# A change to a kernel

A Trainium2 kernel in Tile. Each change is traced through the code before it is run; then its result is given, and at the end why.

## The inputs

From the reference program:

~~~python
D_MODEL = 1024
BATCH = 1
SEQ = 512
DEPTH = 1
HEAD_DIM = 64
NSA_HEADS = 6
NSA_KV_HEADS = 2
NSA_GROUP = NSA_HEADS // NSA_KV_HEADS
RWKV_HEADS = 4
MOBA_HEADS = 6
D_NSA = NSA_HEADS * HEAD_DIM
D_NSA_KV = NSA_KV_HEADS * HEAD_DIM
D_RWKV = RWKV_HEADS * HEAD_DIM
D_MOBA = MOBA_HEADS * HEAD_DIM
D_MIX = D_NSA + D_RWKV + D_MOBA
CMP_LEN = 32
CMP_STRIDE = 16
CMP_HIDDEN = 256
SLC_BLOCK = 64
SLC_TOPK = 16
WINDOW = 512
N_BRANCH = 3
RW_DECAY_LORA = 32
RW_AAA_LORA = 32
RW_GATE_LORA = 64
RW_DECAY_SCALE = 0.606531
RW_LN_EPS = 64e-5
MOBA_BLOCK = 256
MOBA_TOPK = 3
D_FF = 2816
CONV_WIDTH = 3
Q_CHUNK = 128
NORM_EPS = 1e-6
BIG = 1e9
N_IN_NSA = D_NSA + 6 * D_NSA_KV + NSA_HEADS * N_BRANCH
N_IN_RWKV = 3 * D_RWKV + RW_DECAY_LORA + RW_AAA_LORA + RW_GATE_LORA
N_IN_MOBA = 3 * D_MOBA
N_IN = N_IN_NSA + N_IN_RWKV + N_IN_MOBA
kernel_name = 'hymba_nsa_rwkv7_moba_convglu'
_first_inputs = setup_inputs
_narrow_inputs = setup_inputs
~~~

The reference program's inputs, by name, type and shape:

~~~text
x: float32 [1, 512, 1024]
attn_norm: float32 [1, 1024]
w_in: float32 [1, 1024, 3218]
nsa_cmp_pos: float32 [1, 2, 32, 64]
nsa_cmp_w1: float32 [1, 2, 2048, 256]
nsa_cmp_w2: float32 [1, 2, 256, 64]
nsa_out_gain: float32 [1, 384]
rw_mu: float32 [1, 896]
rw_w0: float32 [1, 256]
rw_w2: float32 [1, 32, 256]
rw_a0: float32 [1, 256]
rw_a2: float32 [1, 32, 256]
rw_g2: float32 [1, 64, 256]
rw_k_k: float32 [1, 256]
rw_k_a: float32 [1, 256]
rw_r_k: float32 [1, 4, 64]
rw_lnx_w: float32 [1, 256]
rw_lnx_b: float32 [1, 256]
moba_out_gain: float32 [1, 384]
w_out: float32 [1, 1024, 1024]
ffn_norm: float32 [1, 1024]
ffn_w_in: float32 [1, 1024, 5632]
ffn_conv_w: float32 [1, 3, 2816]
ffn_conv_b: float32 [1, 2816]
ffn_w_out: float32 [1, 2816, 1024]
final_norm: float32 [1024]
~~~

## The kernel

This version passes the check below. Parts that the changes do not touch are left out, as marked.

~~~python
from contextlib import ExitStack
import numpy as np
import concourse.bass as bass
import concourse.tile as tile
from concourse import mybir
from concourse._compat import with_exitstack
import concourse._compat as _compat
def _quiet(msg, *args, **kwargs):
    pass
_compat.warn_once_per_call_stack = _quiet
_compat.log.warn_once_per_call_stack = _quiet
try:
    bass.log.warn_once_per_call_stack = _quiet
# ... lines 14 to 19 stand in the diff
OP = mybir.AluOpType
AX = mybir.AxisListType
S, D, KT, NT = 512, 1024, 8, 4
FF, NJ = 2816, 22
CH, NCH = 64, 8
# ... lines 25 to 36 left out
NCOLS = _n
CST = {}
_n = 0
for _name, _w in (("ident", 128), ("cmask", 512), ("armask", 128), ("offmask", 64), ("i64", 64),
                  ("bones", 128), ("cadd", 128), ("cmul", 128)):
    CST[_name] = (_n, _w)
    _n += _w
# ... lines 44 to 50 stand in the diff
def hybrid_layer(ctx: ExitStack, tc: tile.TileContext, xT, cst, cols, lora, fgain, wA, wVn, wVm, cw1,
                 wO, wF, wG, out, dbg=None):
    nc = tc.nc
    act, dve, pool, pe, sp = nc.scalar, nc.vector, nc.gpsimd, nc.tensor, nc.sync
    sb = ctx.enter_context(tc.tile_pool(name="sb", bufs=1))
    ps = ctx.enter_context(tc.tile_pool(name="ps", bufs=1, space=bass.MemoryType.PSUM))
    dr = ctx.enter_context(tc.tile_pool(name="dr", bufs=2, space=bass.MemoryType.DRAM))
    def mark(label):
        MARKS.append((label, nc.cur_bb.bb.instructions[-1].name))
    def dump(name, ap):
        if dbg and name in dbg:
            sp.dma_start(dbg[name], ap)
    PB = {"mm": 2, "s": 2, "pt": 1, "ot": 1, "rw": 2}
    def bank(tag, name=None):
# ... lines 65 to 84 stand in the diff
    cstt = sb.tile([128, NCST], F32, name="cstt")
    lorat = sb.tile([128, 256], F32, name="lorat")
# ... lines 87 to 89 left out
    ident = con("ident")
    ones = sb.tile([128, 1], F32, name="ones")
    pool.memset(ones, 1.0)
    mhalf = sb.tile([128, 8], F32, name="mhalf")
    pool.memset(mhalf, -0.5)
    scanm = sb.tile([128, 512], F32, name="scanm")
    pool.memset(scanm, 1.0)
    pool.memset(scanm[:, 0:512:64], 0.0)
    omka = sb.tile([128, 2], F32, name="omka")
    rcol = sb.tile([128, 4], F32, name="rcol")
    wcnt = [0]
    def wunit(raw, w, dve_lo=True):
        hi = sb.tile([128, 512], F32R, name="whi", tag="whi", bufs=4)
        lo = sb.tile([128, 512], F32R, name="wlo", tag="wlo", bufs=4)
# ... lines 104 to 107 left out
    def wload(src, w=1024):
        raw = sb.tile([128, 1024], F32, name="wraw", tag="wraw", bufs=2)
        sp.dma_start(raw[:, :w], src)
        return raw
    def wtiles(src, n=8):
        raw = wload(src, n * 128)
        got = []
        for u in range(0, n, 4):
            m = min(4, n - u)
            hi, lo = wunit(raw[:, u * 128:(u + m) * 128], m * 128)
            for i in range(m):
                got.append((hi[:, i * 128:(i + 1) * 128], lo[:, i * 128:(i + 1) * 128]))
        return got
    def mm3(o, a, b, first, last):
        (ah, al), (bh, bl) = a, b
        pe.matmul(o, ah, bh, start=first, stop=False)
        pe.matmul(o, ah, bl, start=False, stop=False)
# ... lines 125 to 142 stand in the diff
        for t in range(NT):
            pe.matmul(p[:, t:t + 1], acc_t[:, t * 128:(t + 1) * 128], ones, start=True, stop=True)
        ms = sm("ms", 4)
        dve.tensor_scalar(ms, p[:, 0:4], 1.0 / D, EPS, op0=OP.mult, op1=OP.add)
        pool.tensor_tensor(rc, ms, mhalf[:, 0:4], op=OP.pow)
        pb = bank(tag, "rb")
        for t in range(NT):
            pe.matmul(pb[:, t * 128:(t + 1) * 128], rc[:, t:t + 1].to_broadcast([128, 128]), ident,
                      start=True, stop=True)
        rb = sb.tile([128, 512], F32, name="rstdb", tag="rstdb", bufs=1)
        act.copy(rb, pb)
        return rb
    def proj_fm(i):
        p = bank("mm")
        w = wtiles(wA[i])
        for k in range(KT):
            mm3(p, w[k], (xh[k], xl[k]), k == 0, k == KT - 1)
        return p
    rstd_box = [None]
    def consts_late():
# ... lines 163 to 179 stand in the diff
        ch = lambda t: t.rearrange("p (c t) -> p c t", c=NCH)
        rbank = lambda: bank("rw" if p == 0 else "s", "rw")
        mark(f'rwpre{p}')
# ... lines 183 to 205 stand in the diff
            pe.matmul(pss[:, 2 * t:2 * t + 2], sq[:, t * 128:(t + 1) * 128], con("bones")[:, 0:128:64],
                      start=True, stop=True)
# ... lines 208 to 211 left out
        prn = rbank()
        for t in range(NT):
# ... lines 214 to 241 stand in the diff
        mark(f'rwG{p}')
        G = t8("G", (128, 4, 2, 2, 2, CH))
        for c0 in (0, 2):
            pbs = rbank(), rbank()
            for cc in (c0, c0 + 1):
                for j, src in ((0, bb), (1, kb)):
                    o = ((cc - c0) * 2 + j) * 128
                    for par, cp in ((0, 0), (1, 1), (0, 1), (1, 0)):
                        (r0, r1), (q0, q1) = R64[par], R64[cp]
# ... lines 251 to 262 stand in the diff
        s1 = dr.tile([128, 4, 2, CH], F32, name="s1")
        sp.dma_start(s1, G[:, :, :, 0, 0, :])
        NB = sb.tile([64, 16, 16], F32, name="NB", tag="NB", bufs=1)
        for i in range(8):
# ... lines 267 to 272 stand in the diff
        for kk in range(15, 0, -1):
            w = 16 - kk
            tmp = sb.tile([64, 16, 16], F32, name="stmp", tag="stmp", bufs=1)
# ... lines 276 to 284 stand in the diff
            s2 = dr.tile([64, 16, 16], F32, name="s2")
            sp.dma_start(s2, src)
            for i in range(8):
                par, b = divmod(i, 4)
                r0 = par * 64 + 16 * b
                sp.dma_start(ch(dst)[r0:r0 + 16, :, 16 * b:16 * b + 16],
                             s2[i * 8:(i + 1) * 8].rearrange("c i j -> i c j"))
        def tok(src):
            pb = rbank()
            for cc in range(4):
                pe.transpose(pb[:, cc * 128:(cc + 1) * 128], src[:, cc * 128:(cc + 1) * 128], ident)
            return pb
        def tt_(lhs, rhs, n=64):
            outs = []
            per = 512 // (2 * n)
            for c0 in range(0, 4, per):
# ... lines 301 to 306 left out
                outs.append(pb)
            return outs
        mark(f'rwtok{p}')
        TM = t8("TM", (128, 4, 512))
        TA = TM[:, 0:2, :].rearrange("p a n -> p (a n)").rearrange("p (c h a t) -> p c h a t", c=4, h=2, a=2)
# ... lines 312 to 338 stand in the diff
            for cc in range(4):
                for cp, par in ((0, 0), (1, 1), (0, 1), (1, 0)):
# ... lines 341 to 345 left out
        for cp, pb in enumerate(tf_([(lambda cc, h: MU[:, cc, h, 0, :], lambda cc, h: bt[:, cc, h, :])])):
            dve.tensor_tensor(CP(ZT, cp), pb, con("i64")[:, None, :].to_broadcast([128, 4, CH]), op=OP.add)
        for cp, pb in enumerate(tf_([(lambda cc, h: bt[:, cc, h, :], lambda cc, h: MU[:, cc, h, 1, :]),
                                     (lambda cc, h: kt[:, cc, h, :], lambda cc, h: vt[:, cc, h, :])])):
            dve.tensor_tensor(CP(W0, cp), pb, b3(eC[:, cp:8:2], CH), op=OP.mult)
# ... lines 351 to 359 stand in the diff
            sn = ch(Sall)[:, c, :]
# ... lines 361 to 366 stand in the diff
                o = (cc * 2 + par) * 64
# ... lines 368 to 375 stand in the diff
                c = 2 * cc + cp
                if c:
                    (r0, r1), (q0, q1) = R64[par], R64[cp]
                    pe.matmul(pbs[par][q0:q1, cc * 64:(cc + 1) * 64], ch(rT)[r0:r1, c, :], St[c][r0:r1], start=True, stop=True)
        for par in range(2):
            pb = pbs[par][:, 0:256].rearrange("p (c x) -> p c x", c=4)
# ... lines 382 to 409 stand in the diff
        res = []
        for lo, hi in ((0, 64), (64, 128)):
            t = q2("qt", dt=F32R)
            act.copy(t[lo:hi], P[lo:hi])
            dve.tensor_tensor(t[64 - lo:128 - lo], P[lo:hi], t[lo:hi].bitcast(F32), op=OP.subtract)
            res.append(t)
        return res
    def evac_k(p):
        P = q2("P")
        dve.tensor_tensor(P, p, rstd_box[0], op=OP.mult)
        kl = q2("kl", dt=F32R)
        res = []
        for lo, hi in ((0, 64), (64, 128)):
            t = q2("kk", dt=F32R)
            act.copy(t[lo:hi], P[lo:hi])
            act.copy(t[64 - lo:128 - lo], P[lo:hi])
            dve.tensor_tensor(kl[lo:hi], P[lo:hi], t[lo:hi].bitcast(F32), op=OP.subtract)
            res.append((t, kl, lo))
        return res
    def proj_v(w_ap, width, nh, gates=None):
        wt = []
        for u in range(4):
            raw = wload(w_ap[:, 2 * u * width:2 * (u + 1) * width], 2 * width)
            for i in range(2):
                hi = q2("vwh", (128, width), F32R)
                lo = q2("vwl", (128, width), F32R)
                r_ = raw[:, i * width:(i + 1) * width]
                act.copy(hi, r_)
                dve.tensor_tensor(lo, r_, hi.bitcast(F32), op=OP.subtract)
                wt.append((hi, lo))
        vv = [q2("vv", (128, NT, 2, 64), F32R) for _ in range(nh)]
        for t in range(NT):
            p = bank("mm")
            for k in range(KT):
                a = (xh[k][:, t * 128:(t + 1) * 128], xl[k][:, t * 128:(t + 1) * 128])
                mm3(p[:, 0:width], a, wt[k], k == 0, k == KT - 1)
            if gates is not None:
                act.activation(gates[:, t, :], p[:, nh * 64:nh * 64 + 18], AF.Sigmoid, scale=rcol[:, t:t + 1])
            for h in range(nh):
                src = p[:, h * 64:(h + 1) * 64]
                act.activation(vv[h][:, t, 0, :], src, AF.Identity, scale=rcol[:, t:t + 1])
                dve.scalar_tensor_tensor(vv[h][:, t, 1, :], src, rcol[:, t:t + 1], vv[h][:, t, 0, :].bitcast(F32),
                                         op0=OP.mult, op1=OP.subtract)
        return vv
    def head(qt, kk, vv, OP_, par, sums):
        kh, kl, lo = kk
        hi = lo + 64
        pth = t8("pth", (128, 13, 128), F32R)
        ptl = t8("ptl", (128, 13, 128), F32R)
        for i in range(NT):
            n = (i + 1) * 128
            s_ = bank("s")
            qs = slice(i * 128, (i + 1) * 128)
            pe.matmul(s_[:, 0:n], qt[:, qs], kh[:, 0:n], start=True, stop=False)
            pe.matmul(s_[:, 0:n], qt[lo:hi, qs], kl[lo:hi, 0:n], start=False, stop=True)
            P = sb.tile([128, 512], F32, name="prob", tag="prob", bufs=3)
            m = sm("m", 1)
            dve.tensor_tensor_reduce(out=P[:, 0:n], in0=s_[:, 0:n], in1=con("cmask")[:, 512 - n:512], scale=1.0,
                                     scalar=3e38, op0=OP.add, op1=OP.min, accum_out=m)
            act.activation(P[:, 0:n], P[:, 0:n], AF.Exp, bias=m, scale=-1.0, accum_out=sums[:, i, par:par + 1])
            t_ = bank("pt")
            for b in range(i + 1):
                pe.transpose(t_[:, b * 128:(b + 1) * 128], P[:, b * 128:(b + 1) * 128], ident)
            src = t_[:, 0:n].rearrange("p (b q) -> p b q", q=128)
            act.copy(pth[:, i:i + 3 * i + 1:3, :], src)
            dve.tensor_tensor(ptl[:, i:i + 3 * i + 1:3, :], src, pth[:, i:i + 3 * i + 1:3, :].bitcast(F32), op=OP.subtract)
        o = bank("ot")
        for b in range(NT):
            w = vv[:, b].rearrange("p a d -> p (a d)")
# ... lines 479 to 485 stand in the diff
        o = bank(tag)
        for t in range(NT):
# ... lines 488 to 494 stand in the diff
        if r is not None:
            dve.tensor_tensor(ss, ss, r, op=OP.mult)
            dve.tensor_tensor(ss, ss, r, op=OP.mult)
        dve.tensor_scalar(ss, ss, 1.0 / 64, EPS, op0=OP.mult, op1=OP.add)
# ... lines 499 to 509 stand in the diff
    def compress(i_tile, kv):
        p = proj_fm(i_tile)
# ... lines 512 to 518 stand in the diff
            for g in range(2):
                lo, hi = g * 64, g * 64 + 64
                v = P[lo:hi, 16 * half:16 * half + 496].rearrange("p (n a) -> p a n", a=16)
                for par in range(2):
# ... lines 523 to 531 stand in the diff
            for v in range(2):
# ... lines 533 to 540 stand in the diff
        dve.tensor_tensor(hg, hd, hd, op=OP.mult)
# ... lines 542 to 545 left out
        pt_ = bank("ot")
        for t in range(2):
            pe.transpose(pt_[:, t * 64:(t + 1) * 64], hd[:, t * 128:(t + 1) * 128], ident[0:64, 0:64])
        hT = q2("hT", (128, 2, 64))
        act.mul(hT.rearrange("p a n -> p (a n)"), pt_[:, 0:128], 0.5)
        return hT
    def w2c(kv, t):
        o = COLS["w2"][0] + kv * 128 + t * 64
        return colt[:, o:o + 64]
    KC = sb.tile([128, 2, 2, 32], F32R, name="KC")
    Vbd = [sb.tile([64, 128], F32, name=f"Vbd{j}") for j in range(3)]
    def compress_k():
        hT = compress(T_KC, 0)
        p = bank("ot")
        for t in range(2):
            pe.matmul(p[0:64, 0:64], w2c(0, t), hT[:, t, :], start=t == 0, stop=t == 1)
        src = p[0:64, 0:64].rearrange("p (g n) -> p g n", g=2)
        act.copy(KC[0:64, :, 0, :], src)
        act.copy(KC[64:128, :, 0, :], src)
        for lo in (0, 64):
            dve.tensor_tensor(KC[lo:lo + 64, :, 1, :], src, KC[0:64, :, 0, :].bitcast(F32), op=OP.subtract)
    def compress_v():
        hT = compress(T_VC, 1)
        p = bank("ot")
        for a in range(2):
            for g in range(2):
                for t in range(2):
                    pe.matmul(p[a * 32:a * 32 + 32, g * 64:g * 64 + 64], hT[:, t, g * 32:g * 32 + 32], w2c(1, t),
                              start=t == 0, stop=t == 1)
        for j in range(3):
            pool.memset(Vbd[j], 0.0)
            for a in range(2):
                g = (2 * j + a) // 3
                act.copy(Vbd[j][a * 32:a * 32 + 32, a * 64:a * 64 + 64], p[a * 32:a * 32 + 32, g * 64:g * 64 + 64])
    def cmp_attention(qs, gates):
        PT = [q2("pct", (64, NT, 128)) for _ in range(3)]
        for i in range(NT):
            s_ = bank("s")
            for h in range(6):
# ... lines 585 to 591 stand in the diff
            m, z = sm("cm", 6), sm("cz", 6)
            dve.tensor_reduce(m, t, axis=AX.X, op=OP.min)
            dve.tensor_tensor(t, t, b3(m, 32), op=OP.subtract)
# ... lines 595 to 599 left out
            dve.tensor_tensor(z, z, gates[:, i, 0:18:3], op=OP.mult)
            dve.tensor_tensor(t, t, b3(z, 32), op=OP.mult)
            tp = bank("pt")
            for j in range(3):
                pe.transpose(tp[0:64, j * 128:(j + 1) * 128], t[:, 2 * j:2 * j + 2, :].rearrange("p h n -> p (h n)"), ident)
            for j in range(3):
# ... lines 606 to 641 stand in the diff
                head(qn[h], kk[h // 3], vn[(b - 1) * 2 + h // 3], OPt, par, sums)
            c = sm("coef", 8).rearrange("p (t h) -> p t h", h=2)
            dve.reciprocal(c, sums)
# ... lines 645 to 651 stand in the diff
        pool.tensor_tensor(ob[0], ob[0], ob[1], op=OP.add)
        oc = bank("ot")
        for i in range(NT):
            pe.matmul(oc[:, i * 128:(i + 1) * 128], PcT[j][:, i, :], Vbd[j], start=True, stop=True)
# ... lines 656 to 666 stand in the diff
        p = bank("mm")
        w = wtiles(wO[dm][:, k0 * 128:k1 * 128], k1 - k0)
        for k in range(k0, k1):
# ... lines 670 to 676 stand in the diff
            mark(f'moba{h}')
            head(mq[h], mk[h], mv[h], OPt, par, sums)
        r = sm("coef", 8)
        dve.reciprocal(r, sums.rearrange("p t h -> p (t h)"))
        oT[5 + j] = finish_pair(pair_tokens(OPt), col("moba_gain", j), r)
        dump(f"omoba{j}", oT[5 + j][0].bitcast(F32))
    x2 = []
    for dm in range(KT):
        mark(f'woutA{dm}')
        p = wout(dm, 0, 5)
        t, xr2 = q2("x2"), q2("xr2")
        sp.dma_start(xr2, xT[dm * 128:(dm + 1) * 128, :])
        dve.tensor_tensor(t, p, xr2, op=OP.add)
        x2.append(t)
    h2 = []
    acc2 = q2("acc2")
    for dm in range(KT):
# ... lines 694 to 700 left out
        if dm == 0:
            act.activation(acc2, x2[dm], AF.Square)
        else:
            sq = q2("sq2")
            act.activation(sq, x2[dm], AF.Square)
            dve.tensor_tensor(acc2, acc2, sq, op=OP.add)
        dump(f"x2_{dm}", x2[dm])
    acts = []
    rb2 = [None]
    def gate_up(j):
        mark(f'gu{j}')
        pu, pg = bank("s"), bank("mm")
        for s_, p in ((1, pg), (0, pu)):
            w = wtiles(wF[j, s_])
            for k in range(KT):
# ... lines 716 to 725 stand in the diff
        act.activation(c, c, AF.Silu)
        pool.tensor_tensor(c, c, rb2[0], op=OP.mult)
        dve.tensor_tensor(c, c, pu, op=OP.mult)
        if j < 8:
            if j % 2 == 0:
                acts8.append(t8("act8", (128, 4, 512), F32R))
# ... lines 732 to 738 stand in the diff
    acts8 = []
    ab = [bank("pt"), bank("ot"), bank("rw"), bank("rw")]
    def down(j, half, banks, w, tts=range(NT)):
        for t in tts:
            a = tuple(z[:, t * 128:(t + 1) * 128] for z in acts[j])
            mm3(banks[t], a, w, j == 0, j == NJ - 1)
    def w_down(j, half):
        raw = wload(wG[j][:, half * 512:(half + 1) * 512], 512)
        return wunit(raw[:, 0:512], 512)
    x2t = {}
    def x2_tokens():
        for half in range(2):
            for t in range(NT):
# ... lines 752 to 758 stand in the diff
    x2_tokens()
    for j in range(NJ):
        if j + 1 < NJ:
            gate_up(j + 1)
# ... lines 763 to 775 stand in the diff
    NR = 8
    ab2 = [bank("mm"), bank("mm"), bank("s"), bank("s")]
    for j in range(NJ - NR):
        mark(f'down2_{j}')
        down(j, 1, ab2, w_down(j, 1))
    mark('tail')
    wr = []
    for j in range(NJ - NR, NJ):
        raw = wload(wG[j][:, 512:1024], 512)
        hi, lo = xt("w2h"), xt("w2l")
        act.copy(hi, raw[:, 0:512])
        dve.tensor_tensor(lo, raw[:, 0:512], hi.bitcast(F32), op=OP.subtract)
        wr.append((hi, lo))
# ... lines 789 to 797 left out
        for half in range(2):
# ... lines 799 to 801 left out
def _constants():
    c = np.zeros((128, NCST), np.float32)
    p = np.arange(128)
    def put(name, a):
        o, w = CST[name]
        c[:, o:o + w] = a.reshape(128, w)
    put("ident", np.eye(128, dtype=np.float32))
    m = np.zeros((128, 512), np.float32)
    m[:, 384:] = np.where(np.arange(128)[None, :] > p[:, None], np.float32(BIGF), 0)
    put("cmask", m)
    s, t = (p % 64)[:, None], np.arange(64)[None, :]
    put("armask", np.stack([s < t, s <= t], 1).astype(np.float32))
    put("offmask", (s // 16 < t // 16).astype(np.float32))
    put("i64", (s == t).astype(np.float32))
    put("bones", (p[:, None] // 64 == p[None, :] // 64).astype(np.float32))
    n = np.arange(32)
    tok = np.arange(4)[None, :, None] * 128 + p[:, None, None]
    ok = (n * 16 + 31 <= tok) & (n < NCMP)
    put("cadd", np.where(ok, np.float32(0), np.float32(BIGF)))
    put("cmul", ok.astype(np.float32))
    return c
def _kt(w):
    k, n = w.shape
    return w.reshape(k // 128, 128, n).transpose(1, 0, 2)
def _layout(x, attn_norm, w_in, nsa_cmp_pos, nsa_cmp_w1, nsa_cmp_w2, nsa_out_gain, rw_mu, rw_w0, rw_w2, rw_a0,
            rw_a2, rw_g2, rw_k_k, rw_k_a, rw_r_k, rw_lnx_w, rw_lnx_b, moba_out_gain, w_out, ffn_norm, ffn_w_in,
            ffn_conv_w, ffn_conv_b, ffn_w_out, final_norm):
    cols = np.zeros((128, NCOLS), np.float32)
    def put(name, a):
        o, w = COLS[name]
        cols[:, o:o + w] = np.asarray(a).reshape(128, w)
    per = lambda v: np.asarray(v).reshape(-1, 128).T
# ... lines 834 to 838 left out
    ps = nsa_cmp_pos[0].reshape(2, 16, 2, 64).transpose(3, 0, 2, 1).reshape(64, 64)
    put("pos", np.concatenate([ps, ps], 0))
    put("w2", nsa_cmp_w2[0].reshape(2, 2, 128, 64).transpose(2, 0, 1, 3))
    w = w_in[0]
    ar = np.arange
    order = [ar(1170 + 128 * i, 1298 + 128 * i) for i in range(7)]
    order += [ar(384, 512), ar(512, 640)]
    order += [np.concatenate([ar(64 * j, 64 * j + 64), ar(192 + 64 * j, 256 + 64 * j)]) for j in range(3)]
    order += [ar(640, 768), ar(896, 1024)]
    order += [ar(2066 + 128 * j, 2194 + 128 * j) for j in range(6)]
    wA = np.stack([_kt(w[:, o]).reshape(128, 1024) for o in order])
    wVn = _kt(w[:, np.concatenate([ar(768, 896), ar(1024, 1170)])]).reshape(128, -1)
    wVm = _kt(w[:, 2834:3218]).reshape(128, -1)
    cw1 = nsa_cmp_w1[0].reshape(2, 16, 128, 256).transpose(0, 2, 1, 3).reshape(2, 128, 4096)
    wO = w_out[0].reshape(8, 128, 8, 128).transpose(2, 1, 0, 3).reshape(8, 128, 1024)
    wF = ffn_w_in[0].reshape(8, 128, 2, NJ, 128).transpose(3, 2, 1, 0, 4).reshape(NJ, 2, 128, 1024)
    wG = ffn_w_out[0].reshape(NJ, 128, 1024)
    lora = np.concatenate([rw_w2[0], rw_a2[0], rw_g2[0]], 0)
    d = dict(xT=x[0].T, cst=_constants(), cols=cols, lora=lora, fgain=final_norm[None], wA=wA, wVn=wVn, wVm=wVm,
             cw1=cw1, wO=wO, wF=wF, wG=wG)
    return {k: np.ascontiguousarray(v) for k, v in d.items()}
def kernel(**inputs):
    import concourse.bacc as _bacc
# ... lines 862 to 865 left out
    for name, a in host.items():
        arrays[f"in_{name}_dram"] = a
        args[name] = nc.dram_tensor(f"in_{name}_dram", a.shape, mybir.dt.from_np(a.dtype), kind="ExternalInput").ap()
    args["out"] = nc.dram_tensor("out_0_dram", (1, S, D), F32, kind="ExternalOutput").ap()
    with tile.TileContext(nc) as tc:
        hybrid_layer(tc, **args)
    r = _run(nc, [arrays], core_ids=[0])
    return r.results[0]["out_0_dram"]
~~~

## The check

Each version is built for the chip and then run in the instruction-level simulator with its race detector on. The run must end, and the outputs must be finite and agree with the reference within bounds. A version can fail by a data race, a semaphore race, a deadlock, NaN or inf, wrong values, a read of memory that it has not written, or a refusal by the build. The simulator fills memory that was never written with NaN and refuses most reads of bytes that still belong to an earlier tile. Tile gives a tile its slot at its first write; tiles of one tag take their slots in the order in which the code first writes them, while other ready work may be reordered; a deadlock over slots is found when the kernel is built.

## Change 1, to the kernel above

~~~diff
--- before.py
+++ after.py
@@ -14,6 +14,7 @@
 except Exception:
     pass
 MARKS = []
+N0, N1, LAG = 3, 3, 2
 F32 = mybir.dt.float32
 F32R = mybir.dt.float32r
 AF = mybir.ActivationFunctionType
@@ -44,7 +45,7 @@
 NCST = _n
 T_R, T_K, T_V, T_LORA, T_KC, T_VC, T_Q, T_KS, T_KW, T_MQ, T_MK = 0, 2, 4, 6, 7, 8, 9, 12, 13, 14, 17
 N_FM = 20
-Q_BUFS = 44
+Q_BUFS, R_BUFS = 23, 22
 def b3(ap, n):
     return ap[:, :, None].to_broadcast([ap.shape[0], ap.shape[1], n])
 @with_exitstack
@@ -65,20 +66,29 @@
         return ps.tile([128, 512], F32, name=name or tag, tag="b_" + tag, bufs=PB[tag])
     def q2(name, shape=(128, 512), dt=F32):
         return sb.tile(list(shape), dt, name=name, tag="q", bufs=Q_BUFS)
+    def r2(name, shape=(128, 512), dt=F32):
+        return sb.tile(list(shape), dt, name=name, tag="rk", bufs=R_BUFS)
     def xt(name, dt=F32R):
         return sb.tile([128, 512], dt, name=name, tag="x", bufs=16)
+    xtn = xt
     def t8(name, shape, dt=F32):
         return sb.tile(list(shape), dt, name=name, tag="t8", bufs=4)
     def sm(name, n, tag="sm", bufs=12):
         return sb.tile([128, n], F32, name=name, tag=tag, bufs=bufs)
-    xr = []
-    for k in range(KT):
-        t = q2(f"xr{k}")
-        sp.dma_start(t, xT[k * 128:(k + 1) * 128, :])
-        xr.append(t)
-        if k == 0:
-            colt = sb.tile([128, NCOLS], F32, name="colt")
-            sp.dma_start(colt, cols)
+    xr = [r2(f"xr{k}") for k in range(KT)]
+    colt = sb.tile([128, NCOLS], F32, name="colt")
+    first = [T_LORA, T_R, T_K, T_V]
+    fraw = [t8("fraw", (128, 1024)) for _ in first]
+    def load_x(k):
+        sp.dma_start(xr[k], xT[k * 128:(k + 1) * 128, :])
+    load_x(0)
+    sp.dma_start(colt, cols)
+    sp.dma_start(fraw[0], wA[first[0]])
+    for i in range(1, 4):
+        load_x(2 * i - 1)
+        sp.dma_start(fraw[i], wA[first[i]])
+        load_x(2 * i)
+    load_x(7)
     def col(name, i=0):
         o = COLS[name][0] + i
         return colt[:, o:o + 1]
@@ -125,18 +135,32 @@
         pe.matmul(o, al, bh, start=False, stop=last)
     mark('norm')
     xh, xl = [], []
-    acc = q2("acc")
+    acc = r2("acc")
+    fw = [[] for _ in first]
+    def first_unit(i, u):
+        raw = fraw[i][:, u * 512:(u + 1) * 512]
+        hi, lo = q2("fwh", dt=F32R), q2("fwl", dt=F32R)
+        act.copy(hi, raw)
+        (pool if u else dve).tensor_tensor(lo, raw, hi.bitcast(F32), op=OP.subtract)
+        fw[i] += [(hi[:, j * 128:(j + 1) * 128], lo[:, j * 128:(j + 1) * 128]) for j in range(4)]
     for k in range(KT):
         h, l = xt("xh"), xt("xl")
         act.activation(h, xr[k], AF.Identity, scale=col("attn_norm", k))
         dve.scalar_tensor_tensor(l, xr[k], col("attn_norm", k), h.bitcast(F32), op0=OP.mult, op1=OP.subtract)
         xh.append(h)
         xl.append(l)
+        if k % 2 == 0:
+            first_unit(k // 2, 0)
+        else:
+            first_unit(k // 2, 1)
         if k == 0:
             act.activation(acc, xr[k], AF.Square)
         else:
-            sq = q2("sq")
-            act.activation(sq, xr[k], AF.Square)
+            sq = r2("sq")
+            if k % 2:
+                pool.tensor_tensor(sq, xr[k], xr[k], op=OP.mult)
+            else:
+                act.activation(sq, xr[k], AF.Square)
             dve.tensor_tensor(acc, acc, sq, op=OP.add)
     def rstd_tokens(acc_t, rc, tag):
         p = bank(tag, "rs")
@@ -163,17 +187,16 @@
         sp.dma_start(cstt, cst)
         sp.dma_start(lorat, lora)
         dve.tensor_scalar(omka, colt[:, COLS["k_a"][0]:COLS["k_a"][0] + 2], -1.0, 1.0, op0=OP.mult, op1=OP.add)
-    def rw_in(i):
+    def rw_in(i, p=None):
         mark(f'rwproj{i}')
-        p = proj_fm(i)
-        if rstd_box[0] is None:
-            rstd_box[0] = rstd_tokens(acc, rcol, "rw")
-        ex = q2("ex", (128, 513))
+        if p is None:
+            p = proj_fm(i)
+        ex = r2("ex", (128, 513))
         pool.memset(ex[:, 0:1], 0.0)
         dve.tensor_tensor(ex[:, 1:513], p, rstd_box[0], op=OP.mult)
-        d = q2("d")
+        d = r2("d")
         pool.tensor_tensor(d, ex[:, 0:512], ex[:, 1:513], op=OP.subtract)
-        o = q2("rwin")
+        o = r2("rwin")
         dve.scalar_tensor_tensor(o, d, col("mu", i), ex[:, 1:513], op0=OP.mult, op1=OP.add)
         return o
     def rw_pair(p, r, k, v, L):
@@ -183,23 +206,25 @@
         cs0 = p * 128
         pw, pa = rbank(), rbank()
         pe.matmul(pw, lorat[0:32, cs0:cs0 + 128], L[0:32], start=True, stop=True)
-        sg = q2("sg")
+        sg = r2("sg")
         act.activation(sg, pw, AF.Sigmoid, bias=col("w0", p))
         pe.matmul(pa, lorat[32:64, cs0:cs0 + 128], L[32:64], start=True, stop=True)
-        a = q2("a")
+        a = r2("a")
         act.activation(a, pa, AF.Sigmoid, bias=col("a0", p))
         pg = rbank()
         pe.matmul(pg, lorat[64:128, cs0:cs0 + 128], L[64:128], start=True, stop=True)
-        g = q2("g")
+        g = r2("g")
         act.copy(g, pg)
-        cs = q2("cs")
+        yield
+        cs = r2("cs")
         dve.tensor_tensor_scan(cs, scanm, sg, 0.0, op0=OP.mult, op1=OP.add)
-        E = q2("E", (128, NCH, CH + 1))
+        E = r2("E", (128, NCH, CH + 1))
         pool.memset(E[:, :, 0:1], 1.0)
         act.activation(E[:, :, 1:CH + 1], ch(cs), AF.Exp, scale=-DECAY)
-        Ei = q2("Ei")
+        Ei = r2("Ei")
         act.activation(Ei, cs, AF.Exp, scale=DECAY)
-        sq = q2("ksq")
+        yield
+        sq = r2("ksq")
         act.activation(sq, k, AF.Square, scale=col("k_k", p))
         pss = rbank()
         for t in range(NT):
@@ -214,28 +239,32 @@
             rb = sb.tile([128, 2, 64], F32, name="rnb", tag="rnb", bufs=2)
             dve.tensor_copy(rb, b3(rn2[:, 2 * t:2 * t + 2], 64))
             pe.matmul(prn[:, t * 128:(t + 1) * 128], rb.rearrange("p a b -> p (a b)"), ident, start=True, stop=True)
-        kkn = q2("kkn")
+        yield
+        kkn = r2("kkn")
         dve.scalar_tensor_tensor(kkn, k, col("k_k", p), prn, op0=OP.mult, op1=OP.mult)
-        t1 = q2("t1")
+        t1 = r2("t1")
         dve.tensor_scalar(t1, a, col("k_a", p), omka[:, p:p + 1], op0=OP.mult, op1=OP.add)
-        k2 = q2("k2")
+        k2 = r2("k2")
         pool.tensor_tensor(k2, k, t1, op=OP.mult)
+        yield
         big = t8("abk", (128, 4, 512))
         AR = big[:, 0:2, :]
         bb, kb = big[:, 2, :], big[:, 3, :]
         dve.scalar_tensor_tensor(ch(AR[:, 0, :]), ch(kkn), -1.0, E[:, :, 0:CH], op0=OP.mult, op1=OP.mult)
         dve.tensor_tensor(ch(AR[:, 1, :]), ch(r), E[:, :, 1:CH + 1], op=OP.mult)
-        t2 = q2("t2")
+        yield
+        t2 = r2("t2")
         pool.tensor_tensor(t2, kkn, a, op=OP.mult)
         dve.tensor_tensor(bb, t2, Ei, op=OP.mult)
         dve.tensor_tensor(kb, k2, Ei, op=OP.mult)
         eC = sm("eC", 8)
         dve.tensor_copy(eC, E[:, :, CH])
-        rb_ = q2("rb_")
+        yield
+        rb_ = r2("rb_")
         dve.scalar_tensor_tensor(rb_, r, col("r_k", p), k2, op0=OP.mult, op1=OP.mult)
         pbn = rbank()
         pe.matmul(pbn, con("bones"), rb_, start=True, stop=True)
-        bv = q2("bv")
+        bv = r2("bv")
         dve.tensor_tensor(bv, pbn, v, op=OP.mult)
         R64 = ((0, 64), (64, 128))
         TS = lambda t: t.rearrange("p (c h x) -> p c h x", c=4, h=2)
@@ -251,12 +280,14 @@
                         c = 2 * cc + cp
                         pe.matmul(pbs[par][q0:q1, o:o + 128], src[r0:r1, c * 64:(c + 1) * 64],
                                   AR[r0:r1, :, c * 64:(c + 1) * 64], start=True, stop=True)
+            yield
             for par in range(2):
                 for k_ in range(2):
                     dve.tensor_tensor(G[:, c0 + k_, par].rearrange("p j a t -> p j (a t)"),
                                       pbs[par][:, k_ * 256:(k_ + 1) * 256].rearrange("p (j n) -> p j n", j=2),
                                       con("armask")[:, None, :].to_broadcast([128, 2, 128]), op=OP.mult)
-        R = q2("R")
+        yield
+        R = r2("R")
         for cc in range(4):
             pool.tensor_tensor(TS(R)[:, cc], G[:, cc, :, 0, 0, :], con("offmask")[:, None, :].to_broadcast([128, 2, CH]), op=OP.mult)
         mark(f'rwsub{p}')
@@ -267,6 +298,7 @@
             par, b = divmod(i, 4)
             r0 = par * 64 + 16 * b
             sp.dma_start(NB[i * 8:(i + 1) * 8], s1[r0:r0 + 16, :, :, 16 * b:16 * b + 16].rearrange("i c h j -> (c h) i j"))
+        yield
         X = sb.tile([64, 16, 16], F32, name="X", tag="X", bufs=1)
         pool.memset(X, 0.0)
         pool.memset(X.rearrange("p i j -> p (i j)")[:, 0:256:17], 1.0)
@@ -276,9 +308,11 @@
             dve.tensor_tensor(tmp[:, 0:kk, 0:w], NB[:, 0:kk, kk:kk + 1].to_broadcast([64, kk, w]),
                               X[:, kk:kk + 1, kk:16].to_broadcast([64, kk, w]), op=OP.mult)
             dve.tensor_tensor(X[:, 0:kk, kk:16], X[:, 0:kk, kk:16], tmp[:, 0:kk, 0:w], op=OP.add)
+        yield
         XX = sb.tile([64, 16, 16], F32, name="XX", tag="XX", bufs=1)
         dve.tensor_copy(XX, X.rearrange("p i j -> p j i"))
-        Dv, DvT = q2("Dv"), q2("DvT")
+        yield
+        Dv, DvT = r2("Dv"), r2("DvT")
         pool.memset(Dv, 0.0)
         pool.memset(DvT, 0.0)
         for src, dst in ((XX, DvT), (X, Dv)):
@@ -312,27 +346,34 @@
         MU = TM[:, 2:4, :].rearrange("p a n -> p (a n)").rearrange("p (c h a t) -> p c h a t", c=4, h=2, a=2)
         TAv, MUv = (z.rearrange("p c h a t -> p (c h) a t") for z in (TA, MU))
         act.copy(TAv[:, :, 0, :], ch(tok(AR[:, 0, :])))
-        bt, kt, vt = q2("bt"), q2("kt"), q2("vt")
+        yield
+        bt, kt, vt = r2("bt"), r2("kt"), r2("vt")
         act.copy(bt, tok(bb))
+        yield
         act.copy(kt, tok(kb))
         act.copy(vt, tok(v))
         bt, kt, vt = TS(bt), TS(kt), TS(vt)
+        yield
         pb, = tt_(lambda cc, h: G[:, cc, h, 1, 0, :], lambda cc, h: vt[:, cc, h, :])
         act.copy(TAv[:, :, 1, :], ch(pb))
         mark(f'rwinv{p}')
-        QT = q2("QT")
+        yield
+        QT = r2("QT")
         pb, = tt_(lambda cc, h: TS(R)[:, cc, h, :], lambda cc, h: TS(DvT)[:, cc, h, :])
         act.copy(QT, pb)
         Y = Dv
         for it in range(3):
-            Yn = q2("Y")
+            yield
+            Yn = r2("Y")
             pb, = tt_(lambda cc, h: TS(QT)[:, cc, h, :], lambda cc, h: TS(Y)[:, cc, h, :])
             dve.tensor_tensor(Yn, pb, Dv, op=OP.add)
             Y = Yn
+        yield
         for i, pb in enumerate(tt_(lambda cc, h: TS(Y)[:, cc, h, :], lambda cc, h: TA[:, cc, h], n=128)):
             act.copy(MU[:, 2 * i:2 * i + 2].rearrange("p c h a t -> p (c h a t)"), pb)
         mark(f'rwZ{p}')
-        ZT, W0, rT = q2("ZT"), q2("W0"), q2("rT")
+        yield
+        ZT, W0, rT = r2("ZT"), r2("W0"), r2("rT")
         CP = lambda t, cp: t.rearrange("p (c q x) -> p c q x", c=4, q=2)[:, :, cp, :]
         def tf_(terms):
             pbs = rbank(), rbank()
@@ -351,9 +392,11 @@
         for cp, pb in enumerate(tf_([(lambda cc, h: MU[:, cc, h, 0, :], lambda cc, h: G[:, cc, h, 0, 1, :])])):
             dve.tensor_tensor(CP(rT, cp), pb, CP(AR[:, 1, :], cp), op=OP.add)
         mark(f'rwchain{p}')
+        yield
         St = [None, ch(W0)[:, 0, :]]
-        Sall = q2("Sall")
+        Sall = r2("Sall")
         for c in range(1, NCH - 1):
+            yield
             pb = rbank()
             for r0, r1 in R64:
                 pe.matmul(pb[r0:r1, 0:64], ch(ZT)[r0:r1, c, :], St[c][r0:r1], start=True, stop=True)
@@ -361,6 +404,7 @@
             dve.scalar_tensor_tensor(sn, pb[:, 0:64], eC[:, c:c + 1], ch(W0)[:, c, :], op0=OP.mult, op1=OP.add)
             St.append(sn)
         mark(f'rwO{p}')
+        yield
         po = rbank()
         for cc in range(4):
             for par in range(2):
@@ -368,8 +412,9 @@
                 for j, rhs in ((0, MU[:, cc, par, 1, :]), (1, vt[:, cc, par, :])):
                     for q0, q1 in R64:
                         pe.matmul(po[q0:q1, o:o + 64], G[q0:q1, cc, par, j, 1, :], rhs[q0:q1], start=j == 0, stop=j == 1)
-        O = q2("O")
+        O = r2("O")
         act.copy(O, po)
+        yield
         pbs = rbank(), rbank()
         for cc in range(4):
             for par, cp in ((0, 0), (1, 1), (0, 1), (1, 0)):
@@ -382,28 +427,33 @@
             Ov = TS(O)[:, :, par, :]
             dve.tensor_tensor(Ov[64:128, 0:1], Ov[64:128, 0:1], pb[64:128, 0:1], op=OP.add)
             dve.tensor_tensor(Ov[:, 1:4], Ov[:, 1:4], pb[:, 1:4], op=OP.add)
+        yield
         mean, var, rs = sm("mean", 8), sm("var", 8), sm("rs", 8)
         dve.tensor_reduce(mean, ch(O), axis=AX.X, op=OP.add)
         dve.tensor_scalar(mean, mean, 1.0 / 64, None, op0=OP.mult)
-        cen = q2("cen")
+        yield
+        cen = r2("cen")
         dve.tensor_tensor(ch(cen), ch(O), b3(mean, CH), op=OP.subtract)
-        csq = q2("csq")
+        csq = r2("csq")
         act.activation(csq, cen, AF.Square)
+        yield
         dve.tensor_reduce(var, ch(csq), axis=AX.X, op=OP.add)
         dve.tensor_scalar(var, var, 1.0 / 64, LN_EPS, op0=OP.mult, op1=OP.add)
         pool.tensor_tensor(rs, var, mhalf, op=OP.pow)
-        on = q2("on")
+        yield
+        on = r2("on")
         dve.tensor_tensor(ch(on), ch(cen), b3(rs, CH), op=OP.mult)
         pt_ = tok(on)
-        y = q2("y")
+        yield
+        y = r2("y")
         act.activation(y, pt_, AF.Identity, scale=col("lnx_w", p), bias=col("lnx_b", p))
         pool.tensor_tensor(y, y, bv, op=OP.add)
-        o = q2("o")
+        o = r2("o")
         dve.tensor_tensor(o, y, g, op=OP.mult)
-        oh, ol = q2("oh", dt=F32R), q2("ol", dt=F32R)
+        oh, ol = r2("oh", dt=F32R), r2("ol", dt=F32R)
         act.copy(oh, o)
         dve.tensor_tensor(ol, o, oh.bitcast(F32), op=OP.subtract)
-        return oh, ol
+        oT[3 + p] = oh, ol
     def evac_q(p):
         P = q2("P")
         dve.scalar_tensor_tensor(P, p, -0.125, rstd_box[0], op0=OP.mult, op1=OP.mult)
@@ -479,7 +529,7 @@
             for j, t in ((0, pth), (1, ptl)):
                 pe.matmul(o[:, b * 128:512], w, t[:, 4 * b:3 * b + 4, :], start=b == 0 and j == 0,
                           stop=b == NT - 1 and j == 1)
-        tmp = q2("otmp")
+        tmp = r2("otmp")
         act.copy(tmp[0:64], o[64:128])
         dve.tensor_tensor(OP_[par * 64:par * 64 + 64, :], o[0:64], tmp[0:64], op=OP.add)
     def pair_tokens(OPt, tag="ot"):
@@ -488,7 +538,7 @@
             pe.transpose(o[:, t * 128:(t + 1) * 128], OPt[:, t * 128:(t + 1) * 128], ident)
         return o
     def finish_pair(src, gain_col, r=None):
-        sq = q2("sqo")
+        sq = r2("sqo")
         act.activation(sq, src, AF.Square)
         ss, c0 = sm("ss", 8), sm("c0", 8)
         dve.tensor_reduce(ss, sq.rearrange("p (h d) -> p h d", d=64), axis=AX.X, op=OP.add)
@@ -499,11 +549,11 @@
         pool.tensor_tensor(c0, ss, mhalf, op=OP.pow)
         if r is not None:
             dve.tensor_tensor(c0, c0, r, op=OP.mult)
-        on = q2("ono")
+        on = r2("ono")
         dve.tensor_tensor(on.rearrange("p (h d) -> p h d", d=64), src.rearrange("p (h d) -> p h d", d=64),
                           b3(c0, 64), op=OP.mult)
         pt_ = pair_tokens(on, "ot")
-        oh, ol = q2("oh", dt=F32R), q2("ol", dt=F32R)
+        oh, ol = (r2 if r is None else xtn)("oh", dt=F32R), (r2 if r is None else xtn)("ol", dt=F32R)
         act.activation(oh, pt_, AF.Identity, scale=gain_col)
         dve.scalar_tensor_tensor(ol, pt_, gain_col, oh.bitcast(F32), op0=OP.mult, op1=OP.subtract)
         return oh, ol
@@ -512,7 +562,7 @@
         P = q2("cP")
         dve.tensor_tensor(P, p, rstd_box[0], op=OP.mult)
         o0 = COLS["pos"][0] + kv * 32
-        bhl = t8("bhl", (128, 16, 128), F32R)
+        bhl = []
         for half in range(2):
             blk = q2("blk", (128, 8, 2, 32))
             pool.memset(blk[:, :, :, NCMP:32], 0.0)
@@ -523,9 +573,11 @@
                     pos = colt[lo:hi, o0 + par * 16 + half * 8:o0 + par * 16 + half * 8 + 8]
                     dve.tensor_tensor(blk[par * 64:par * 64 + 64, :, g, 0:NCMP], v[:, par:16:2, :], b3(pos, NCMP), op=OP.add)
             f = blk.rearrange("p a g n -> p a (g n)")
-            h = bhl[:, half * 8:half * 8 + 8]
-            act.copy(h[:, :, 0:64], f)
-            dve.tensor_tensor(h[:, :, 64:128], f, h[:, :, 0:64].bitcast(F32), op=OP.subtract)
+            for u in range(2):
+                h = q2("bhl", (128, 4, 128), F32R)
+                act.copy(h[:, :, 0:64], f[:, 4 * u:4 * u + 4])
+                dve.tensor_tensor(h[:, :, 64:128], f[:, 4 * u:4 * u + 4], h[:, :, 0:64].bitcast(F32), op=OP.subtract)
+                bhl.append(h)
         ph = bank("pt")
         for u in range(4):
             raw = wload(cw1[kv, :, u * 1024:(u + 1) * 1024])
@@ -533,8 +585,8 @@
                 hi, lo = wunit(raw[:, v * 512:(v + 1) * 512], 512)
                 for i in range(2):
                     tp = u * 4 + v * 2 + i
-                    pe.matmul(ph[:, 0:256], bhl[:, tp, :], hi[:, i * 256:(i + 1) * 256], start=tp == 0, stop=False)
-                    pe.matmul(ph[:, 0:256], bhl[:, tp, :], lo[:, i * 256:(i + 1) * 256], start=False, stop=tp == 15)
+                    pe.matmul(ph[:, 0:256], bhl[tp // 4][:, tp % 4, :], hi[:, i * 256:(i + 1) * 256], start=tp == 0, stop=False)
+                    pe.matmul(ph[:, 0:256], bhl[tp // 4][:, tp % 4, :], lo[:, i * 256:(i + 1) * 256], start=False, stop=tp == 15)
         hl, hd, hg = q2("hl", (64, 256)), q2("hd", (64, 256)), q2("hg", (64, 256))
         act.copy(hl, ph[64:128, 0:256])
         dve.tensor_tensor(hd, ph[0:64, 0:256], hl, op=OP.add)
@@ -585,7 +637,7 @@
                 pe.matmul(s_[:, h * 64:h * 64 + 64], qs[h][:, i * 128:(i + 1) * 128],
                           KC[:, h // 3].rearrange("p a n -> p (a n)"), start=True, stop=True)
             sv = s_[:, 0:384].rearrange("p (h a n) -> p h a n", h=6, a=2)
-            t = q2("ct", (128, 6, 32))
+            t = r2("ct", (128, 6, 32))
             ca, cm = con("cadd")[:, i * 32:(i + 1) * 32], con("cmul")[:, i * 32:(i + 1) * 32]
             dve.tensor_tensor(t, sv[:, :, 0, :], ca[:, None, :].to_broadcast([128, 6, 32]), op=OP.add)
             dve.tensor_tensor(t, t, sv[:, :, 1, :], op=OP.add)
@@ -606,36 +658,70 @@
                 act.copy(PT[j][:, i, :], tp[0:64, j * 128:(j + 1) * 128])
         return PT
     consts_late()
-    L = rw_in(T_LORA)
+    oT = [None] * 8
+    fb = [bank("mm"), bank("mm"), bank("pt"), bank("ot")]
+    mark('first')
+    for k in range(KT):
+        for i in range(4):
+            mm3(fb[i], fw[i][k], (xh[k], xl[k]), k == 0, k == KT - 1)
+    rstd_box[0] = rstd_tokens(acc, rcol, "rw")
+    L = rw_in(T_LORA, fb[0])
     act.activation(L[0:32], L[0:32], AF.Tanh)
     act.activation(L[64:128], L[64:128], AF.Sigmoid)
-    o_rw = []
-    rin = [[rw_in(T_R + p), rw_in(T_K + p), rw_in(T_V + p)] for p in range(2)]
-    oT = [None] * 8
-    for p in range(2):
-        oT[3 + p] = rw_pair(p, *rin[p], L)
-        dump(f"orw{p}", oT[3 + p][0].bitcast(F32))
+    rin0 = [rw_in(T_R, fb[1]), rw_in(T_K, fb[2]), rw_in(T_V, fb[3])]
+    rin1 = []
+    def run(g, n):
+        for _ in range(n):
+            try:
+                next(g)
+            except StopIteration:
+                return True
+        return False
     gates = sb.tile([128, NT, 18], F32, name="gates")
-    mark('cmpk')
-    compress_k()
-    mark('cmpv')
-    compress_v()
-    qn = [None] * 6
-    for j in range(3):
+    qn, ks, kw, vn, mq, mk = [None] * 6, [], [], [], [], []
+    def f_q(j):
         mark(f'nq{j}')
         qn[j], qn[3 + j] = evac_q(proj_fm(T_Q + j))
-    mark('nk')
-    ks = evac_k(proj_fm(T_KS))
-    kw = evac_k(proj_fm(T_KW))
-    mark('nv')
-    vn = proj_v(wVn, 274, 4, gates)
+    def f_k(dst, t):
+        mark('nk')
+        dst += evac_k(proj_fm(t))
+    def f_ck():
+        mark('cmpk')
+        compress_k()
+    def f_cv():
+        mark('cmpv')
+        compress_v()
+    def f_vn():
+        mark('nv')
+        vn.extend(proj_v(wVn, 274, 4, gates))
+    fill = [lambda: rin1.append(rw_in(T_R + 1)), lambda: rin1.append(rw_in(T_K + 1)),
+            lambda: rin1.append(rw_in(T_V + 1)), f_ck, f_cv, lambda: f_q(0), lambda: f_q(1), lambda: f_q(2),
+            lambda: f_k(ks, T_KS), lambda: f_k(kw, T_KW), f_vn]
+    g0, g1 = rw_pair(0, *rin0, L), None
+    d0 = d1 = False
+    nf = 0
+    while fill or not d0 or not d1:
+        if fill:
+            fill.pop(0)()
+            nf += 1
+            if nf == 3:
+                g1 = rw_pair(1, *rin1, L)
+        d0 = d0 or run(g0, N0)
+        if g1 is not None and nf >= 3 + LAG:
+            d1 = d1 or run(g1, N1)
+    for p in range(2):
+        dump(f"orw{p}", oT[3 + p][0].bitcast(F32))
     mark('cmpatt')
     PcT = cmp_attention(qn, gates)
+    def f_mqk(j):
+        mark(f'mqk{j}')
+        mq.extend(evac_q(proj_fm(T_MQ + j)))
+        mk.extend(evac_k(proj_fm(T_MK + j)))
     for j in range(3):
         mark(f'nsa{j}')
-        ob, cf = [], []
+        ob = []
         for b, kk in ((1, ks), (2, kw)):
-            OPt = q2("OPt")
+            OPt = r2("OPt")
             sums = sm("sums", 8, bufs=12).rearrange("p (t h) -> p t h", h=2)
             for par in range(2):
                 h = 2 * j + par
@@ -645,7 +731,7 @@
             o1 = 6 * j + b
             dve.tensor_tensor(c, c, gates[:, :, o1:o1 + 4:3], op=OP.mult)
             o = pair_tokens(OPt)
-            t = q2("ob")
+            t = r2("ob")
             dve.tensor_tensor(t.rearrange("p (h d) -> p h d", d=64), o.rearrange("p (h d) -> p h d", d=64),
                               b3(c.rearrange("p t h -> p (t h)"), 64), op=OP.mult)
             ob.append(t)
@@ -656,11 +742,7 @@
         dve.tensor_tensor(ob[0], ob[0], oc, op=OP.add)
         oT[j] = finish_pair(ob[0], col("nsa_gain", j))
         dump(f"onsa{j}", oT[j][0].bitcast(F32))
-    mq, mk = [], []
-    for j in range(3):
-        mark(f'mqk{j}')
-        mq += evac_q(proj_fm(T_MQ + j))
-        mk += evac_k(proj_fm(T_MK + j))
+        f_mqk(j)
     mark('mv')
     mv = proj_v(wVm, 384, 6)
     def wout(dm, k0, k1):
@@ -670,7 +752,7 @@
             mm3(p, w[k - k0], oT[k], k == k0, k == k1 - 1)
         return p
     for j in range(3):
-        OPt = q2("OPt")
+        OPt = r2("OPt")
         sums = sm("sums", 8, bufs=12).rearrange("p (t h) -> p t h", h=2)
         for par in range(2):
             h = 2 * j + par
@@ -716,10 +798,10 @@
                 mm3(p, w[k], h2[k], k == 0, k == KT - 1)
         if j == 0:
             rb2[0] = rstd_tokens(acc2, sb.tile([128, 4], F32, name="rcol2"), "ot")
-        ge = q2("ge", (128, 514))
+        ge = r2("ge", (128, 514))
         pool.memset(ge[:, 0:2], 0.0)
         dve.tensor_tensor(ge[:, 2:514], pg, rb2[0], op=OP.mult)
-        c = q2("cv")
+        c = r2("cv")
         act.activation(c, ge[:, 2:514], AF.Identity, scale=col("conv_w", 44 + j), bias=col("conv_b", j))
         dve.scalar_tensor_tensor(c, ge[:, 1:513], col("conv_w", 22 + j), c, op0=OP.mult, op1=OP.add)
         dve.scalar_tensor_tensor(c, ge[:, 0:512], col("conv_w", j), c, op0=OP.mult, op1=OP.add)
@@ -732,7 +814,7 @@
             b = acts8[-1]
             h, l = b[:, 2 * (j % 2), :], b[:, 2 * (j % 2) + 1, :]
         else:
-            h, l = q2("acth", dt=F32R), q2("actl", dt=F32R)
+            h, l = (q2 if j < 19 else r2)("acth", dt=F32R), (q2 if j < 19 else r2)("actl", dt=F32R)
         act.copy(h, c)
         dve.tensor_tensor(l, c, h.bitcast(F32), op=OP.subtract)
         acts.append((h, l))
@@ -752,7 +834,7 @@
                 p = bank("s")
                 for i in range(4):
                     pe.transpose(p[:, i * 128:(i + 1) * 128], x2[half * 4 + i][:, t * 128:(t + 1) * 128], ident)
-                o = q2("x2t")
+                o = r2("x2t")
                 act.copy(o, p)
                 x2t[t, half] = o
     gate_up(0)
@@ -763,13 +845,13 @@
         mark(f'down{j}')
         down(j, 0, ab, w_down(j, 0))
     ssum = [sm("ssum", 2, bufs=12) for _ in range(NT)]
-    fg = q2("fg0"), q2("fg1")
+    fg = xt("fg0", F32), xt("fg1", F32)
     for half in range(2):
         sp.dma_start(fg[half], fgain[:, half * 512:(half + 1) * 512].to_broadcast([128, 512]))
     def fin(t, half, p):
         y = x2t[t, half]
         dve.tensor_tensor(y, p, y, op=OP.add)
-        scr = q2("scr")
+        scr = r2("scr")
         act.activation(scr, y, AF.Square, accum_out=ssum[t][:, half:half + 1])
     for t in range(NT):
         fin(t, 0, ab[t])
~~~

### Trace

Step 1. The hunks in order.
- Constants: `N0, N1, LAG = 3, 3, 2`; `Q_BUFS, R_BUFS = 23, 22` replaces 44 slots of tag `q`.
- New `r2` (tag `rk`), alias `xtn`. `xr` goes to `rk`; four `fraw` in `t8`; new DMA order.
- Norm: `acc`, `sq` in `rk`; `first_unit` writes 16 `q` tiles `fwh`/`fwl`; odd squares move to `pool`.
- `rw_in` takes an optional bank and uses `rk`.
- `rw_pair` becomes a generator with yields; its `q2` tiles become `r2`; it stores `oT[3 + p]`.
- `head`, `finish_pair`: temporaries in `rk`; the result pair in `rk`, or in `x` when `r` is given.
- `compress`: `bhl` becomes four `q` tiles instead of one `t8` tile.
- Main: four first projections in `mm`, `mm`, `pt`, `ot`; a `fill` list interleaved with the two generators; `f_mqk(j)` inside the NSA loop.
- FFN: `ge`, `cv`, late `acth`, `x2t`, `scr` in `rk`; `fg` in `x`.

Step 2. Space. `q` was 44 slots of 2080 B (the largest was `E`, 8·65·4) = 91520 B. Now `q` holds at most 2048 B: 23·2048 = 47104, plus 22·2080 = 45760, giving 92864. Growth is 1344 B per partition. Other visible terms: `x` 32768, `t8` 32768, `whi`/`wlo`/`wraw` 24576, `prob` 6144, `rstdb` 2048, `cstt` 5120, `lorat` 1024, `scanm` 2048, NB/X/XX/stmp 4096, `rnb` 1024, KC/Vbd/gates about 2336, small ones about 600. Together about 207400. `colt` has a hidden width, about 1800 B from the names that `_layout` and the readers show. That is near 209200 against the roughly 208 KiB (212992 B) the Trainium skill's SBUF page calls usable on trn2. It appears to fit; left-out lines keep the sum from being exact.

Step 3. Operands of the new pieces. `pool.tensor_tensor(sq, xr[k], xr[k], op=OP.mult)` and the `pool if u else dve` subtraction read and write SBUF only (`raw` is `fraw`, `hi` is `q`), so the PSUM ban on GpSimd is not touched. `first_unit(k // 2, ...)` covers i = 0..3, u = 0, 1, so each `fw[i]` has eight entries before `fw[i][k]` is read. `fraw[i]` is written whole by its DMA. `rstd_box[0]` is set before `rw_in(T_LORA, fb[0])`. The `bhl[tp // 4][:, tp % 4, :]` indices run 0..15 over 4×4. These close.

Step 4. First projections: do four open banks collide? `fb` takes both `mm`, the `pt` and the `ot` bank, and each accumulation group has its own bank, so the `start` of one clears no other's bits. `rstd_tokens` uses `rw`. The 16 `fw` tiles fit in 23 `q` slots and end with the first projections.

Step 5. Generator against `t8` (4 slots). Does the interleave hold more than four? Counting yields, segments run three per trip; g0 does 1-3 on trip 1 and g1 begins on trip 5. `abk` of pair 0 lives to segment 22 (trip 8), `G` and `TM` to segment 30 (trip 10). On trip 6 `abk` of pair 1 is the fourth. `G` of pair 1 is first written in segment 8, trip 7, and must wait for `abk` of pair 0. Segment 22 of g0 uses bank tag `rw` and new `rk` tiles that follow nothing blocked, while g1 uses bank tag `s`; it can go ahead. `TM` of pair 1 then waits for the `po` matmuls of g0, which need neither `kt` of pair 1 nor the slot of `O`. The wait is met.

Step 6. `rk` (22 slots). Start: 8 `xr`, `acc`, `sq` tiles. Trip 5: `L`, `r1`, `k1`, `v1`, `g`, `bv`, `R`, `Dv`, `DvT`, `bt`, `kt`, `vt` = 12, plus at most five from g1: 17. Trip 6 peaks at 18. Under 22.

Step 7. `q` (23 slots) along the fill list. `f_ck` and `f_cv` leave no `q` tile alive after `hT` is consumed. `f_q(0..2)`: `evac_q` leaves two `qt` each, 6 in total. `evac_k` leaves `kl` and two `kk`: 3 for `ks`, 3 for `kw`. Alive before `f_vn`: 12. Free: 11.

Step 8. `f_vn` calls `proj_v(wVn, 274, 4, gates)`, whose body the diff does not alter. It writes `hi = q2("vwh", (128, width), F32R)` and `lo = q2("vwl", ...)` for u = 0..3, i = 0, 1: 16 tiles of tag `q`. Eleven fit: `wt[0]`..`wt[4]` and the `hi` of `wt[5]`. The `lo` of `wt[5]` needs a 24th slot. Can one become free through reordered work?

Step 9. Release of a weight. `wt[0]` is read for every t: `mm3(p[:, 0:width], a, wt[k], k == 0, k == KT - 1)` with t = 0..3. Each t takes `p = bank("mm")`, and `PB["mm"]` is 2. t = 0 and t = 1 can run k = 0..4 and then need `wt[5]`. t = 2 needs an `mm` bank, which comes back only once t = 0 has run k = 7 and its readers are done. So `wt[0]` still has its t = 2 and t = 3 readers ahead, and so has each of `wt[1]`..`wt[4]`. No weight slot is released before `wt[5]`..`wt[7]` are written.

Step 10. Release of the other 12. Every `qt` in `qn` is read by `cmp_attention` and by `head` in both branches; `ks` and `kw` are read by `head` for all three j. A `head` may run its scores early, but its output matmul reads `vv`, which comes from this same stalled `proj_v`. Each head keeps `pth` and `ptl` until then, so four `t8` slots allow two heads, while freeing a `qt` takes its heads in both b = 1 and b = 2, four heads down the list. `ks` and `kw` are read later still. Nothing releases one of the 12.

Step 11. The cycle: `lo` of `wt[5]` waits for a `q` slot; those slots wait for `wt[7]` or for what this same `proj_v` writes (`gates`, `vv`); both wait for `wt[5]`. Reordering cannot open it, since first writes within a tag keep code order. In the old version 12 + 16 + 4 = 32 fitted in 44.

Step 12. The second call repeats it: before `mv = proj_v(wVm, 384, 6)` six `mq` and nine `mk` tiles are alive, 15 of 23, and 16 weights are wanted again with the same two `mm` banks.

Step 13. Remaining places. `fg` in `x` makes 2 + 16 tiles with `w2h`/`w2l` in 16 slots; the readers of `wr` are left out, so that is not settled. `h2` is also in left-out lines. Neither matters for the order of failure.

Step 14. Weighing. Operands, banks, `t8` and `rk` close; space is tight but appears to fit, with refusal for space the smaller risk. The shortage in tag `q` is certain on every schedule: 28 tiles must be live together in 23 slots. The forecast is a slot deadlock found when the kernel is built, at the `vwl` tiles of the first `proj_v`.

Verdict before the run: it deadlocks (chance of passing: 4 in 100).

### Result

The version deadlocked.

~~~text
DeadlockException: Deadlock detected!
Tile mm_1885 (needed by I-1886, InstMatmult from kernel.py::133) is waiting for a slot of tag 'b_mm' of pool 'ps' (bufs=2); all of that tag's slots are held by mm_1817, mm_1851.
Tile wraw_2667 (needed by I-2668, InstDMACopy from kernel.py::120) is waiting for a slot of tag 'wraw' (without tag= or offset=, a tile's tag is its name) of pool 'sb' (bufs=2); all of that tag's slots are held by wraw_1793, wraw_1803.
Tile vwl_1800 (needed by I-1802, InstTensorTensor from kernel.py::488) is waiting for a slot of tag 'q' of pool 'sb' (bufs=23); all of that tag's slots are held by kk_1556, kk_1560, kk_1666, kk_1670, kl_1555, kl_1665, qt_1096, qt_1099, qt_1210, qt_1213, qt_1362, qt_1365, vwh_1775, vwh_1779, vwh_1785, vwh_1789, vwh_1795, vwh_1799, vwl_1776, vwl_1780, vwl_1786, vwl_1790, vwl_1796.
Tile prob_2404 (needed by I-2406, InstCustomDveAnt from kernel.py::517) is waiting for a slot of tag 'prob' (without tag= or offset=, a tile's tag is its name) of pool 'sb' (bufs=3); all of that tag's slots are held by prob_2368, prob_2379, prob_2391.
Tile s_2440 (needed by I-2441, InstMatmult from kernel.py::513) is waiting for a slot of tag 'b_s' of pool 'ps' (bufs=2); all of that tag's slots are held by s_2401, s_2429.
If the tiles on a line above must be live at the same time, raise bufs= for their tag or give some of them another tag.
  line 952, in kernel: with tile.TileContext(nc) as tc:
~~~

## Trying a fix

Steps 7 to 11 found this. The line for vwl_1800 lists 12 tiles named qt, kk and kl plus 11 named vwh and vwl, all 23 slots of tag 'q'. The line for mm_1885 is the bank of t = 2 from step 9, held behind mm_1817 and mm_1851. A repair has to free weights while later ones arrive; four banks in proj_v do so in both calls, including the one in step 12.

~~~diff
--- before.py
+++ after.py
@@ -489,9 +489,11 @@
                 wt.append((hi, lo))
         vv = [q2("vv", (128, NT, 2, 64), F32R) for _ in range(nh)]
+        vb = [bank("mm"), bank("mm"), bank("pt"), bank("ot")]
+        for k in range(KT):
+            for t in range(NT):
+                a = (xh[k][:, t * 128:(t + 1) * 128], xl[k][:, t * 128:(t + 1) * 128])
+                mm3(vb[t][:, 0:width], a, wt[k], k == 0, k == KT - 1)
         for t in range(NT):
-            p = bank("mm")
-            for k in range(KT):
-                a = (xh[k][:, t * 128:(t + 1) * 128], xl[k][:, t * 128:(t + 1) * 128])
-                mm3(p[:, 0:width], a, wt[k], k == 0, k == KT - 1)
+            p = vb[t]
             if gates is not None:
                 act.activation(gates[:, t, :], p[:, nh * 64:nh * 64 + 18], AF.Sigmoid, scale=rcol[:, t:t + 1])
~~~

Each weight pair now serves all four t before the next pair is needed, so its slots return without wt[7]. The first call then ends with 12 + 4 tiles in 23 slots, the second with 15 + 6. SBUF space is unchanged. The banks pt and ot are free of rw_pair, which uses rw and s, and each group keeps its own bank. The remaining risk is a later shortage: PcT with the mq and mk tiles reaches about 22 of 23, and the tiles of h2 and the tail rest on left-out lines. Chance of passing: 77 in 100.

The patched version passed the check.

The pass bears out that the weights were held by token groups that had not yet had an `mm` bank. The patch changes the loop order and the banks together, so the run does not tell the two apart; the second call was mended with the first and never tested alone. "A repair has to free weights while later ones arrive" is too strict: with `f_vn` placed before the `f_q` and `f_k` entries, the first call would want 16 + 4 = 20 of 23 slots, though that would not by itself mend the second call. The patch cures the fault and keeps 23 and 22 slots and the interleave. It gives up an overlap: in the written order no token group can be read out until the others have only their last `k` left, and `pt` and `ot` are held through the loop over k. The version was not run on a chip.

## Why change 1 failed

The trace and the try had it right. The rule is in the check's slot statement: within a tag first writes follow the code's order, so a tile waits for a release that nothing later in that tag can bring forward. With t as the outer loop and two `mm` banks, no weight could reach its last reader, at t = 3, before `wt[7]` was written. Before the change the same `proj_v` was protected by the 44 slots of tag `q`.

On a chip. The build stops while the instructions are being ordered, so no program exists and nothing reaches a chip.

The trace in hindsight. Steps 7 to 9 and 11 decided it.

Step 10, "four heads down the list", is false: in order (b = 1: h0, h1; b = 2: h0, h1), `qn[0]` is last read by the third head. Its `t8` limit is not what the message shows holding the heads: it lists waits for `prob` and `b_s`, none for `t8`.

Step 11, "12 + 16 + 4 = 32", omits the recurrence's `oh`, `ol` pairs, then also in `q`: 36 of 44.

Step 12's second shortage was not run by itself; the patched version mends both calls in the one body. Step 2 rested partly on left-out lines. The patched version leaves the 23 and 22 slots and `fg` in `x` as they were, so its pass settles the space of step 2 and the open point of step 13.

To carry over. When a tag's `bufs` is cut, add up at each call the tiles already live and those the call holds until its last loop trip, and check whether the earlier ones can be released only through that call's own result.
